# A change to a kernel

A Trainium2 kernel in raw Bass. Each change is traced through the code before it is run; then its result is given, and at the end why.

## The inputs

From the reference program:

~~~python
D_MODEL = 1024
BATCH = 1
SEQ = 256
DEPTH = 2
N_MIXERS = 2
EPS = 1e-6
ML_H = 4
ML_DV = 2 * D_MODEL // ML_H
ML_DQK = ML_DV // 2
ML_QK = ML_H * ML_DQK
ML_V = ML_H * ML_DV
ML_PROJ = 2 * ML_QK + 2 * ML_V + 2 * ML_H
ML_CHUNK = 64
CONV_K = 4
DA_DH = 64
DA_DV = 2 * DA_DH
DA_H = D_MODEL // DA_DV
DA_QK = DA_H * 2 * DA_DH
DA_PROJ = 2 * DA_QK + DA_H * DA_DV
DA_EPS = 1e-5
Q_BLOCK = 128
N_GROUPS = 4
EXPERTS_PER_GROUP = 8
N_EXPERTS = N_GROUPS * EXPERTS_PER_GROUP
TOP_K_IN_GROUP = 2
D_EXPERT = D_MODEL // 4
TOK_BLOCK = 128
kernel_name = 'hybrid_mlstm_diffattn_hmoe'
_drawn_inputs = setup_inputs
def setup_inputs(seed: int = 0) -> dict:
    key = jax.random.key(seed)
    ks = jax.random.split(key, 32)
    n_a = (DEPTH + 1) // 2
    n_b = DEPTH // 2
    D = D_MODEL
    def nrm(k, shape, scale):
        return jax.random.normal(k, shape, jnp.float32) * scale
    return {
        'x': nrm(ks[0], (BATCH, SEQ, D), 1.0),
        'norm_mix': 1.0 + nrm(ks[1], (DEPTH, D), 0.01),
        'norm_ffn': 1.0 + nrm(ks[2], (DEPTH, D), 0.01),
        'ml_w_in': nrm(ks[3], (n_a, D, ML_PROJ), D ** -0.5),
        'ml_conv': nrm(ks[4], (n_a, CONV_K, 2 * ML_QK), 0.5),
        'ml_b_i': nrm(ks[5], (n_a, ML_H), 0.1),
        'ml_b_f': jnp.linspace(3.0, 6.0, ML_H)[None, :] + nrm(ks[6], (n_a, ML_H), 0.01),
        'ml_norm': 1.0 + nrm(ks[7], (n_a, ML_V), 0.01),
        'ml_w_out': nrm(ks[8], (n_a, ML_V, D), ML_V ** -0.5),
        'da_w_in': nrm(ks[9], (n_b, D, DA_PROJ), D ** -0.5),
        'da_lq1': nrm(ks[10], (n_b, DA_DH), 0.1),
        'da_lk1': nrm(ks[11], (n_b, DA_DH), 0.1),
        'da_lq2': nrm(ks[12], (n_b, DA_DH), 0.1),
        'da_lk2': nrm(ks[13], (n_b, DA_DH), 0.1),
        'da_norm': 1.0 + nrm(ks[14], (n_b, DA_DV), 0.01),
        'da_w_out': nrm(ks[15], (n_b, DA_H * DA_DV, D), (DA_H * DA_DV) ** -0.5),
        'moe_w_group': nrm(ks[16], (DEPTH, D, N_GROUPS), D ** -0.5),
        'moe_b_group': nrm(ks[17], (DEPTH, N_GROUPS), 0.01),
        'moe_w_expert': nrm(ks[18], (DEPTH, D, N_EXPERTS), D ** -0.5),
        'moe_b_expert': nrm(ks[19], (DEPTH, N_EXPERTS), 0.01),
        'moe_w_gu': nrm(ks[20], (DEPTH, N_EXPERTS, D, 2 * D_EXPERT), D ** -0.5),
        'moe_w_down': nrm(ks[21], (DEPTH, N_EXPERTS, D_EXPERT, D), D_EXPERT ** -0.5),
        'final_norm': 1.0 + nrm(ks[22], (D,), 0.01),
    }
def setup_inputs(seed=0):
    import zlib
    import numpy as np
    out = dict(_drawn_inputs(seed))
    spreads = {}
    factors = {'ml_b_i': 64.0,
     'ml_norm': 12.755,
     'da_lq1': 6.59,
     'da_norm': 31.059,
     'moe_b_group': 26.403,
     'moe_b_expert': 10.792,
     'final_norm': 30.831,
     'norm_ffn': 6.371}
    for name, (base, spread) in spreads.items():
        noise = np.random.default_rng([zlib.crc32(name.encode()), seed]).standard_normal(out[name].shape)
        drawn = base * np.exp(spread * noise) if base else spread * noise
        out[name] = __import__('jax').numpy.asarray(drawn.astype(out[name].dtype))
    for name, factor in factors.items():
        out[name] = (out[name] * factor).astype(out[name].dtype)
    return out
~~~

## The kernel

This version passes the check below. Parts that the changes do not touch are left out, as marked.

~~~python
import math
from contextlib import ExitStack
import concourse.bass as bass
from concourse import mybir
F32 = mybir.dt.float32
F32R = mybir.dt.float32r
BF16 = mybir.dt.bfloat16
I32 = mybir.dt.int32
ALU = mybir.AluOpType
ACT = mybir.ActivationFunctionType
AX_X = mybir.AxisListType.X
P = 128
D = 1024
T = 256
NT = T // P
DC = D // P
EPS = 1e-6
HM = 4
DQK = 256
DV = 512
QC = 2 * HM * DQK // P
# ... lines 22 to 24 left out
HA = 8
# ... lines 26 to 29 left out
EG = 8
E = G * EG
F = D // 4
LOGITS = G + E
BIG = 1e30
LAMBDA_INIT = 0.8 - 0.6 * math.exp(-0.3 * 1)
UNIT = 2048
RING = 12
CH = 512
# ... lines 39 to 47 stand in the diff
W_TOP = 128
XS = NPOS + W_TOP
UE = 3
U_ML_IN = 24
U_ML_OUT = 8
U_MOE = UE * 47
U_DA_IN = 12
U_DA_OUT = 4
U0_ML_OUT = U_ML_IN
U0_MOE0 = U0_ML_OUT + U_ML_OUT
U0_DA_IN = U0_MOE0 + U_MOE
U0_DA_OUT = U0_DA_IN + U_DA_IN
U0_MOE1 = U0_DA_OUT + U_DA_OUT
U_ALL = U0_MOE1 + U_MOE
SPLIT0 = {"ml_in": 0, "ml_out": U_ML_IN}
SPLIT0["da_in"] = U_ML_IN + U_ML_OUT
SPLIT0["da_out"] = SPLIT0["da_in"] + U_DA_IN
# ... lines 65 to 71 left out
C_RANKED = N_KEPT
# ... lines 73 to 75 left out
def ranked_column(wide, base, rank):
    at = C_RANKED
    for w, b, lo, hi in COL_RUNS:
        if (w, b) == (wide, base) and lo <= rank < hi:
            return at + rank - lo
        at += hi - lo
# ... lines 82 to 98 left out
SLOT_COL = []
PARTS = []
LAST_PART = []
for _slot, (_kind, _k) in enumerate(SLOTS):
    if _kind == "kept":
        _own = [(KEPT_W, _k)]
    elif _kind == "over":
# ... lines 106 to 109 left out
    for _n, (_w, _col) in enumerate(_own):
# ... lines 111 to 113 left out
N_PART = len(PARTS)
COLS_MADE = 7 + P // KEPT_W + sum(1 + P // _w for _w, _, _, _ in COL_RUNS) + P // 32
OVER_PART = min(_n for _n, _part in enumerate(PARTS) if _part.col >= C_OVER)
RANK, CNT, CUM, LEFT, FROM, CAP, OVER, OVER_FROM, UNITS, BEFORE = range(1, 11)
C_CONV = 0
C_MLN = TAPS * QC
C_DAN = C_MLN + VC
N_COLS = C_DAN + 1
def program(nc, x, norm_mix, norm_ffn, ml_w_in, ml_conv, ml_b_i, ml_b_f, ml_norm, ml_w_out,
# ... lines 123 to 125 left out
    with ExitStack() as ctx:
# ... lines 127 to 130 left out
        ring = sb("ring", [P, RING, UNIT])
        xres = sb("xres", [P, NT, D])
        xTh = sb("xTh", [P, DC, T], F32R)
        xTl = sb("xTl", [P, DC, T], F32R)
        wh = sb("wh", [P, BUFS, CH], F32R)
        wl = sb("wl", [P, BUFS, CH], F32R)
        big = sb("big", [P, 12 * 1024])
        qkT = big[:, 0:QC * T].rearrange("p (c t) -> p c t", c=QC)
        v_sb = big[:, 4096:8192].rearrange("p (i v) -> p i v", i=NT)
        og = big[:, 8192:12288].rearrange("p (i v) -> p i v", i=NT)
        vA = big[:, 4096:6144].rearrange("p (i v) -> p i v", i=NT)
# ... lines 142 to 144 left out
        pos_row = big[:, 8960:8960 + 2 * T].rearrange("p (k t) -> p k t", k=2)
# ... lines 146 to 156 left out
        lgT = wk[0:LOGITS, 1536:1536 + T]
        gr = wk[0:HM, 0:8 * T].rearrange("h (r t) -> h r t", t=T)
        hitT = sb("hitT", [P, 2, T], F32R)
# ... lines 160 to 174 left out
        conv_u = sb("conv_u", [P, 2, T])
# ... lines 176 to 182 left out
        att_r = sb("att_r", [P, HA, 4])
        ones = sb("ones", [P, P])
        earlier = sb("earlier", [P, P])
# ... lines 186 to 197 left out
        xnh = xTh[:, :, :].rearrange("p c t -> p (c t)").rearrange("p (i d) -> p i d", i=NT)
        xnl = xTl[:, :, :].rearrange("p c t -> p (c t)").rearrange("p (i d) -> p i d", i=NT)
# ... lines 200 to 202 left out
        gT = wk[0:2 * HM, 2048:2048 + T]
# ... lines 204 to 214 left out
        ps = ctx.enter_context(nc.psum_tensor("ps", [P, 8, 512], F32))
        unit_loaded = [sem(f"unit_loaded{i}") for i in range(RING)]
        h_made = sem("h_made")
        l_made = sem("l_made")
        chunk_used = sem("chunk_used")
# ... lines 220 to 248 left out
        xl_ready = sem("xl_ready")
# ... lines 250 to 292 left out
        qk_ready = sem("qk_ready")
        vo_read = sem("vo_read")
# ... lines 295 to 327 left out
        wm_in = ml_w_in[0].rearrange("(p c) n -> p c n", c=DC)
        wd_in = da_w_in[0].rearrange("(p c) n -> p c n", c=DC)
        wm_out = ml_w_out[0].rearrange("(c p) n -> p c n", p=P)
        wd_out = da_w_out[0].rearrange("(c p) n -> p c n", p=P)
        def unit(u):
            return ring[:, u % RING, :]
        def unit_is_there(eng, u):
            eng.wait_ge(unit_loaded[u % RING], 16 * (u // RING + 1))
        block = ctx.enter_context(nc.Block())
        MIX = [("ml_in", 0, U_ML_IN), ("ml_out", U0_ML_OUT, U_ML_OUT), ("da_in", U0_DA_IN, U_DA_IN), ("da_out", U0_DA_OUT, U_DA_OUT)]
        def slot_free(sp, u):
            old = u - RING
            if old < 0:
                return
            for stage, u0, n in MIX:
                if u0 <= old < u0 + n:
                    sp.wait_ge(l_made, 4 * (SPLIT0[stage] + old - u0 + 1))
                    return
            layer = 0 if old < U0_DA_IN else 1
            slot, k = divmod(old - (U0_MOE0, U0_MOE1)[layer], UE)
            sp.wait_ge(gu_mm if k < 2 else y_mm, layer * N_PART + LAST_PART[slot] + 1)
        @block.sync
        def _(sp):
            def load(u, src, shape):
# ... lines 352 to 361 stand in the diff
            def moe(layer):
                gu = moe_w_gu[layer].rearrange("e (p c) f -> e p c f", c=DC)
                dn = moe_w_down[layer].rearrange("e (c p) n -> e p c n", c=2)
                u0 = (U0_MOE0, U0_MOE1)[layer]
                for slot, (kind, k) in enumerate(SLOTS):
                    if kind == "kept":
                        for j in range(UE):
                            src = gu[k, :, 4 * j:4 * j + 4, :] if j < 2 else dn[k, :, :, :]
                            load(u0 + UE * slot + j, src, src.shape[1])
                        continue
# ... lines 372 to 375 left out
                    at = SLOT_COL[slot]
                    e = sp.value_load(expert_of[0:1, at:at + 1], min_val=0, max_val=E - 1)
                    any_left = sp.value_load(used[0:1, at:at + 1], min_val=0, max_val=1)
                    for j in range(UE):
                        u = u0 + UE * slot + j
                        slot_free(sp, u)
                        src = gu[bass.ds(e, 1), :, 4 * j:4 * j + 4, :] if j < 2 else dn[bass.ds(e, 1), :, :, :]
                        sp.dma_start(unit(u).rearrange("p (c n) -> p c n", c=src.shape[2]),
                                     src.rearrange("e p c f -> p (e c) f"), cond=any_left).then_inc(unit_loaded[u % RING], 16)
# ... lines 385 to 387 left out
            sp.dma_start(w_gate[:], wm_in[:, :, U_ML_IN // 2 * 512:]).then_inc(w_gate_loaded, 16)
            load_in(0, wm_in, range(RING // 2))
            sp.dma_start(b_i[:], ml_b_i.rearrange("o h -> h o")).then_inc(consts_loaded, 16)
            sp.dma_start(b_f[:], ml_b_f.rearrange("o h -> h o")).then_inc(consts_loaded, 16)
            sp.dma_start(g_ffn[:], norm_ffn.rearrange("l (p c) -> p l c", c=DC)).then_inc(consts_loaded, 16)
            for layer in range(2):
                sp.dma_start(w_rout[:, layer, :, 0:G], moe_w_group[layer].rearrange("(p c) g -> p c g", c=DC)).then_inc(consts_loaded, 16)
                sp.dma_start(w_rout[:, layer, :, G:], moe_w_expert[layer].rearrange("(p c) g -> p c g", c=DC)).then_inc(consts_loaded, 16)
                for i in range(NT):
                    sp.dma_start(b_rout[:, layer, i, 0:G], moe_b_group[layer:layer + 1, :].to_broadcast([P, G])).then_inc(consts_loaded, 16)
# ... lines 398 to 407 stand in the diff
            sp.dma_start(ring[:, 0, 0:D], final_norm.rearrange("(o d) -> o d", o=1).to_broadcast([P, D])).then_inc(g_fin_loaded, 16)
            for i in range(NT):
                sp.wait_ge(out_ready, i + 1)
                sp.dma_start(out[0, i * P:(i + 1) * P, :], xn[:, i, :]).then_inc(out_stored, 16)
            sp.wait_ge(out_stored, 16 * NT)
        @block.gpsimd
        def _(pool):
            pool.dma_start(par_rows[C_CONV:C_MLN, :], ml_conv[0].rearrange("j (c p) -> (j c) p", p=P)).then_inc(par_loaded, 16)
            pool.dma_start(par_rows[C_MLN:C_DAN, :], ml_norm[0].rearrange("(c p) -> c p", p=P)).then_inc(par_loaded, 16)
# ... lines 417 to 459 left out
            at = 0
            for wide, base, lo, hi in COL_RUNS:
                table(nc.gpsimd.iota(rank_of[:, at:at + hi - lo], [[1, hi - lo]], base=lo, channel_multiplier=0,
                                     allow_small_or_imprecise_dtypes=True))
                for p0 in range(0, P, wide):
                    table(nc.gpsimd.iota(rel[p0:p0 + wide, C_RANKED + at:C_RANKED + at + hi - lo], [[0, hi - lo]], base=base + 1,
                                         channel_multiplier=1, allow_small_or_imprecise_dtypes=True))
                at += hi - lo
# ... lines 468 to 477 left out
        def _(act):
            warmed = [0]
            def warm(func):
                if warmed[0]:
                    act.wait_ge(act_warm, warmed[0])
                nc.scalar.activation(warm_out[:], warm_in[:], func).then_inc(act_warm, 1)
                warmed[0] += 1
            def norm(n):
                if n:
                    warm(ACT.Sqrt)
                for i in range(NT):
# ... lines 489 to 495 left out
                    nc.scalar.activation(st[:, 4 + i:5 + i], st[:, 2 + i:3 + i], ACT.Sqrt).then_inc(root_ready, 1)
            def evac_T(n, g_col):
                for c in range(DC):
                    act.wait_ge(xn_T, 4 * n + c // 2 + 1)
                    nc.scalar.mul(xTh[:, c, :], ps[:, 4 + c // 2, c % 2 * T:(c % 2 + 1) * T], g_col[:, c:c + 1]).then_inc(xh_ready, 1)
            def make_h(ch, c, src):
                if ch >= BUFS:
                    act.wait_ge(chunk_used, ch - (BUFS - 1))
                nc.scalar.copy(wh[:, c % BUFS, :], src).then_inc(h_made, 1)
            def first_h(u0, ch0, n=BUFS):
                unit_is_there(act, u0)
                for c in range(n):
                    make_h(ch0 + c, c, unit(u0)[:, c * CH:(c + 1) * CH])
            def output(u0, ch0, chunks, T0, n, g_cols):
                def pair(b):
                    act.wait_ge(y_T, T0 // 2 + b + 1)
                    for c in (2 * b, 2 * b + 1):
                        nc.scalar.mul(xTh[:, c % DC, :], ps[:, 4 + b % 4, c % 2 * T:(c % 2 + 1) * T], g_cols(c)).then_inc(yh_ready, 1)
                for b in range(4):
                    pair(b)
                for c in range(BUFS, 2 * chunks):
                    if c % 4 == 0:
                        unit_is_there(act, u0 + c // 4)
                    make_h(ch0 + c, c, unit(u0 + c // 4)[:, c % 4 * CH:(c % 4 + 1) * CH])
                    if c % 4 == 3 and c // 4 + 3 < chunks // 2:
                        pair(c // 4 + 3)
            def split_block(u0, ch0, nb, after, there=BUFS):
                for c in range(there if nb == 0 else 0, DC):
                    u = u0 + 2 * nb + c // 4
                    if c % 4 == 0:
                        unit_is_there(act, u)
                    make_h(ch0 + 8 * nb + c, c, unit(u)[:, c % 4 * CH:(c % 4 + 1) * CH])
                    if nb and c in AFTER:
                        after(nb - 1, AFTER.index(c))
            act.wait_ge(warm_ready, 1)
            warm(ACT.Sqrt)
# ... lines 532 to 535 left out
            def ml_after(nb, k):
                c = 4 * nb + k
                if nb < 4:
                    act.wait_ge(chunk_used, 8 * (nb + 1))
                    if c >= 2:
                        act.wait_ge(qk_ready, c - 1)
                    w = par[:, C_CONV + (TAPS - 1) * QC + c:C_CONV + (TAPS - 1) * QC + c + 1]
                    nc.scalar.mul(conv_u[:, c % 2, :], ps[:, c % 8, 0:T], w).then_inc(conv_tap, 1)
                if 0 < c <= QC:
                    act.wait_ge(conv_done, c)
                    nc.scalar.activation(qkT[:, c - 1, :], conv_u[:, (c - 1) % 2, :], ACT.Silu).then_inc(qk_ready, 1)
                if nb >= 4 and k % 2 == 0:
                    b, i = (nb - 4) % 4, k // 2
                    act.wait_ge(chunk_used, 8 * (nb + 1))
                    src = ps[:, (2 * b + i) % 8, :]
                    if nb < 8:
                        nc.scalar.copy(v_sb[:, i, b * DV:(b + 1) * DV], src).then_inc(vo_read, 1)
                    else:
                        nc.scalar.activation(og[:, i, b * DV:(b + 1) * DV], src, ACT.Sigmoid).then_inc(vo_read, 1)
# ... lines 555 to 568 left out
            warm(ACT.Exp)
# ... lines 570 to 576 left out
            first_h(U0_ML_OUT, 4 * SPLIT0["ml_out"])
            warm(ACT.Sqrt)
            for h in range(HM):
# ... lines 580 to 586 left out
                if h == HM - 2:
                    act.wait_ge(hms, 1)
                    nc.scalar.activation(st[:, 16:22], st[:, 8:14], ACT.Sqrt).then_inc(hroot, 1)
            act.wait_ge(hms, 2)
            nc.scalar.activation(st[:, 22:24], st[:, 14:16], ACT.Sqrt).then_inc(hroot, 1)
            output(U0_ML_OUT, 4 * SPLIT0["ml_out"], VC, 0, 0, lambda c: par[:, C_MLN + c:C_MLN + c + 1])
            def experts(layer):
                n0 = layer * N_PART
                def window(n):
# ... lines 596 to 602 left out
                    at = act.value_load(first_at[0:1, part.col:part.col + 1], min_val=0, max_val=XS - part.wide)
                    nc.scalar.copy(xw[:, n % 2, :, 0:part.wide], Xs[:, :, bass.ds(at, part.wide)]).then_inc(xw_ready, 1)
                def y_high(n):
                    part = PARTS[n]
                    act.wait_ge(y_mm, n0 + n + 1)
                    nc.scalar.copy(yh[:, 0:8 * part.wide], ps[:, 7, 0:8 * part.wide]).then_inc(yh_made, 1)
# ... lines 609 to 614 left out
                for n, part in enumerate(PARTS):
# ... lines 616 to 624 left out
            def moe(layer):
# ... lines 626 to 628 left out
                warm(ACT.Exp)
                act.wait_ge(log_mm, layer + 1)
                nc.scalar.copy(lgT, ps[0:LOGITS, 0, 0:T]).then_inc(lgT_ready, 1)
                nc.scalar.copy(xnh, xn).then_inc(xnh_ready, 1)
# ... lines 633 to 636 left out
                act.wait_ge(ediff, layer + 1)
                nc.scalar.activation(st[:, 28:30], st[:, 26:28], ACT.Exp).then_inc(eexp, 1)
                warm(ACT.Silu)
                for c in range(0, DC, 2):
                    act.wait_ge(gath_mm, DC * layer + c + 1)
                    nc.scalar.mul(Xs[:, c, 0:NPOS], ps[:, c, :], g_ffn[:, layer, c:c + 1]).then_inc(xs_act, 1)
                experts(layer)
            moe(0)
            norm(2)
# ... lines 646 to 659 stand in the diff
                if h >= 2:
                    act.wait_ge(aw_T, h - 1)
                for i in range(NT):
                    seg = slice(i * P, (2 * i + 1) * P)
                    for c in range(2):
                        k = 4 * b + 2 * i + c
                        nc.scalar.activation(ew[:, b, c, seg], ps[:, 2 * (1 - b) + c, seg], ACT.Exp,
                                             bias=st[:, 16 + k:17 + k], scale=DH ** -0.5,
                                             accum_out=st[:, 24 + k:25 + k]).then_inc(aex, 1)
            def keep_turned(h):
                act.wait_ge(aw_T, h + 1)
                nc.scalar.copy(awT[h], ps[:, 6, 0:384]).then_inc(awT_ready, 1)
            def head_squares(h):
                act.wait_ge(apv_read, h + 1)
                if h:
                    act.wait_ge(att_sq, h)
                for i in range(NT):
                    sq = nc.scalar.activation(conv_u[:, i, 0:DVA], og[:, i, h * DVA:(h + 1) * DVA], ACT.Square,
                                              accum_out=st[:, 40 + HA * i + h:41 + HA * i + h])
                sq.then_inc(att_sq, 1)
            def values_kept(b, i):
                act.wait_ge(chunk_used, 4 * SPLIT0["da_in"] + 8 * (b + 5))
                nc.scalar.copy(vA[:, i, b * 512:(b + 1) * 512], ps[:, 4 + i, :]).then_inc(vo_read, 1)
            def half_root(half):
# ... lines 684 to 725 stand in the diff
            output(U0_DA_OUT, 4 * SPLIT0["da_out"], HA, VC, 2, lambda c: lam_s[:, 6:7])
            moe(1)
            norm(4)
        @block.vector
        def _(dve):
            steps = [0]
            def done(ins):
                steps[0] += 1
                ins.then_inc(dve_step, 1)
# ... lines 735 to 747 left out
            def evac_T(n, g_col):
                for c in range(DC):
                    if c % 2 == 0:
                        dve.wait_ge(xh_ready, DC * n + c + 2)
                    nc.vector.scalar_tensor_tensor(out=xTl[:, c, :], in0=ps[:, 4 + c // 2, c % 2 * T:(c % 2 + 1) * T],
                                                   scalar=g_col[:, c:c + 1], in1=xTh[:, c, :].bitcast(F32),
                                                   op0=ALU.mult, op1=ALU.subtract).then_inc(xl_ready, 1)
            def make_l(ch, c, src):
                dve.wait_ge(h_made, ch + 1)
                b = c % BUFS
                nc.vector.tensor_tensor(wl[:, b, :], src, wh[:, b, :].bitcast(F32), ALU.subtract).then_inc(l_made, 1)
            def first_l(u0, ch0, n=BUFS):
                for c in range(n):
                    make_l(ch0 + c, c, unit(u0)[:, c * CH:(c + 1) * CH])
            def output(u0, ch0, chunks, T0, n, g_cols):
                def pair(b):
                    dve.wait_ge(yh_ready, T0 + 2 * b + 2)
                    for c in (2 * b, 2 * b + 1):
                        nc.vector.scalar_tensor_tensor(out=xTl[:, c % DC, :], in0=ps[:, 4 + b % 4, c % 2 * T:(c % 2 + 1) * T],
                                                       scalar=g_cols(c), in1=xTh[:, c % DC, :].bitcast(F32),
# ... lines 768 to 770 left out
                for c in range(BUFS, 2 * chunks):
                    make_l(ch0 + c, c, unit(u0 + c // 4)[:, c % 4 * CH:(c % 4 + 1) * CH])
                    if c % 4 == 3 and c // 4 + 3 < chunks // 2:
                        pair(c // 4 + 3)
                residual(n, chunk_used, ch0 + 2 * chunks)
            def split_block(u0, ch0, nb, after, there=BUFS):
                for c in range(there if nb == 0 else 0, DC):
                    make_l(ch0 + 8 * nb + c, c, unit(u0 + 2 * nb + c // 4)[:, c % 4 * CH:(c % 4 + 1) * CH])
                    if nb and c in AFTER:
                        after(nb - 1, AFTER.index(c))
# ... lines 781 to 803 left out
            nc.vector.tensor_copy(gT, ps[0:2 * HM, 7, 0:T]).then_inc(gates_copied, 1)
            def ml_after(nb, k):
# ... lines 806 to 809 left out
                src = ps[:, c % 8, 0:T]
                dve.wait_ge(conv_tap, c + 1)
                for tap in range(TAPS - 2, -1, -1):
                    lag = TAPS - 1 - tap
                    w = par[:, C_CONV + tap * QC + c:C_CONV + tap * QC + c + 1]
                    ins = nc.vector.scalar_tensor_tensor(out=u[:, lag:T], in0=src[:, 0:T - lag], scalar=w,
                                                         in1=u[:, lag:T], op0=ALU.mult, op1=ALU.add)
# ... lines 817 to 820 left out
            for nb in range(12):
# ... lines 822 to 833 left out
                if nb == 6:
                    dve.wait_ge(gates_sel, 1)
                    nc.vector.tensor_scalar(gr[:, 0, :], ps[0:HM, 7, 0:T], b_i[:, 0:1], None, ALU.add).then_inc(gates_read, 1)
                    nc.vector.tensor_scalar(gr[:, 4, :], ps[0:HM, 7, T:2 * T], b_f[:, 0:1], None, ALU.add).then_inc(gates_read, 1)
# ... lines 838 to 854 left out
            for h in range(HM):
                R = ps[:, h // 2, (h % 2) * T:(h % 2 + 1) * T]
                nc.vector.tensor_tensor(wT[:, h, 0:P], R[:, 0:P], neg_ts[:], ALU.add)
                nc.vector.tensor_copy(wT[:, h, P:T], R[:, P:T])
                nc.vector.tensor_tensor(wT[:, h, T:T + P], R[:, P:T], neg_ts[:], ALU.add).then_inc(dm_ready, 1)
            def head_out(h):
# ... lines 861 to 867 left out
                for i in range(NT):
                    sl = og[:, i, h * DV:(h + 1) * DV]
                    dve.wait_ge(vo_read, 8 + 2 * h + i + 1)
# ... lines 871 to 882 left out
            for h in range(HM):
# ... lines 884 to 889 left out
                if h == 1:
                    first_l(U0_ML_OUT, 4 * SPLIT0["ml_out"])
# ... lines 892 to 897 left out
            output(U0_ML_OUT, 4 * SPLIT0["ml_out"], VC, 0, 0, lambda c: par[:, C_MLN + c:C_MLN + c + 1])
            def per(k):
                return per_expert[:, k:k + 1]
            def columns(bank, layer, lo, hi, made, known):
                n, own = hi - lo, slice(lo, hi)
# ... lines 903 to 926 left out
            def experts(layer):
                n0 = layer * N_PART
                def a_turned(n):
# ... lines 930 to 934 left out
                    at = dve.value_load(first_at[0:1, part.col:part.col + 1], min_val=0, max_val=XS - part.wide)
                    dve.wait_ge(a_T, n0 + n + 1)
                    nc.vector.tensor_tensor(aT[:, :, 0:part.wide], ps[:, 6, 0:2 * part.wide].rearrange("p (k s) -> p k s", k=2),
                                            w_row[:, :, bass.ds(at, part.wide)].to_broadcast([P, 2, part.wide]), ALU.mult).then_inc(aT_ready, 1)
# ... lines 939 to 951 left out
                for n, part in enumerate(PARTS):
# ... lines 953 to 969 left out
            def moe(layer):
# ... lines 971 to 980 left out
                def first_max(dst, vals, mx, k, tmp):
# ... lines 982 to 984 left out
                    done(nc.vector.tensor_tensor(dst, tmp, st[:, 22:24].rearrange("p (i o) -> p i o", o=1).to_broadcast([P, NT, k]), ALU.is_equal))
# ... lines 986 to 1026 left out
                kept = slice(0, N_KEPT)
# ... lines 1028 to 1072 left out
            first_l(U0_DA_IN, 4 * SPLIT0["da_in"])
            evac_T(2, g_mix[:, 1, :])
            def maxima(h):
                k = 4 * (h % 2)
                dve.wait_ge(asc_mm, h + 1)
                for i in range(NT):
                    red = nc.vector.tensor_reduce(st[:, 8 + k + 2 * i:10 + k + 2 * i], ps[:, 2 - k // 2:4 - k // 2, i * P:(2 * i + 1) * P], AX_X, ALU.max)
                done(red)
                nc.vector.tensor_scalar(st[:, 16 + k:20 + k], st[:, 8 + k:12 + k], -DH ** -0.5, None, ALU.mult).then_inc(asc_max, 1)
            def combine(h):
                b = h % 2
                dve.wait_ge(aex, 4 * (h + 1))
                done(nc.vector.reciprocal(att_r[:, h, :], st[:, 24 + 4 * b:28 + 4 * b]))
                done(nc.vector.scalar_tensor_tensor(out=st[:, 56:58], in0=st[:, 24 + 4 * b:28 + 4 * b:2], scalar=lam_s[:, 5:6],
                                                    in1=att_r[:, h, 1:4:2], op0=ALU.mult, op1=ALU.mult))
                for i in range(NT):
                    seg = slice(i * P, (2 * i + 1) * P)
                    nc.vector.scalar_tensor_tensor(out=ew[:, b, 0, seg], in0=ew[:, b, 1, seg], scalar=st[:, 56 + i:57 + i], in1=ew[:, b, 0, seg],
                                                   op0=ALU.mult, op1=ALU.add).then_inc(aw_ready, 1)
                dve.wait_ge(aw_ready, 2 * h + 2)
            def head_out_att(h):
                dve.wait_ge(apv, h + 1)
                for i in range(NT):
                    mul = nc.vector.tensor_scalar(og[:, i, h * DVA:(h + 1) * DVA], ps[:, VALUE_BANK[h], i * P:(i + 1) * P],
                                                  att_r[:, h, 2 * i:2 * i + 1], None, ALU.mult)
                mul.then_inc(apv_read, 1)
            def half_squares(half):
                own = st[:, 40:56].rearrange("p (i h) -> p i h", i=NT)[:, :, half * HA // 2:(half + 1) * HA // 2]
                dve.wait_ge(att_sq, HA // 2 * (half + 1))
                nc.vector.tensor_scalar(own, own, 1.0 / DVA, DA_EPS, ALU.mult, ALU.add).then_inc(hms, 1)
            def half_out(half):
                own = st[:, 40:56].rearrange("p (i h) -> p i h", i=NT)[:, :, half * HA // 2:(half + 1) * HA // 2]
                dve.wait_ge(hroot, 3 + half)
                done(nc.vector.reciprocal(own, own))
                for i in range(NT):
# ... lines 1108 to 1137 stand in the diff
            moe(1)
            norm(4)
        @block.tensor
        def _(pe):
            def split_mm(dst, lhs, rhs, start, stop):
                pe.matmul(dst, lhs[0], rhs[0], start=start, stop=False)
                pe.matmul(dst, lhs[1], rhs[0], start=False, stop=False)
                return pe.matmul(dst, lhs[0], rhs[1], start=False, stop=stop)
            def input_T(n):
                if n:
                    pe.wait_ge(res_done, 4 * n)
                for i in range(NT):
                    pe.wait_ge(xn_ready, NT * n + i + 1)
                    for c in range(DC):
                        col = (c % 2) * T + i * P
# ... lines 1153 to 1160 left out
                if n == 0:
                    pe.wait_ge(xl_ready, DC)
            def x_tile(c, i):
                return xTh[:, c, i * P:(i + 1) * P], xTl[:, c, i * P:(i + 1) * P]
            def w_chunk(ch, cols=slice(0, CH)):
                return wh[:, ch % BUFS, cols], wl[:, ch % BUFS, cols]
            def project_T(ch0, nb, n):
                for c in range(DC):
                    if nb == 0:
                        pe.wait_ge(xl_ready, DC * n + c + 1)
                    ch = ch0 + 8 * nb + c
                    pe.wait_ge(l_made, ch + 1)
                    for cc in range(4):
                        mm = split_mm(ps[:, (nb % 2) * 4 + cc, 0:T], w_chunk(ch, slice(cc * P, (cc + 1) * P)),
                                      (xTh[:, c, :], xTl[:, c, :]), c == 0, c == DC - 1)
                    mm.then_inc(chunk_used, 1)
            def project(ch0, nb, bank):
                for c in range(DC):
                    ch = ch0 + 8 * nb + c
                    pe.wait_ge(l_made, ch + 1)
                    for i in range(NT):
                        mm = split_mm(ps[:, bank + i, :], x_tile(c, i), w_chunk(ch), c == 0, c == DC - 1)
                    mm.then_inc(chunk_used, 1)
            def output(ch0, chunks, T0, to_T, before):
                def pair(b):
                    if b >= 4:
                        pe.wait_ge(yl_ready, T0 + 2 * b - 6)
                    for c in (2 * b, 2 * b + 1):
                        before(c)
                        for i in range(NT):
                            mm = to_T(ps[:, 4 + b % 4, c % 2 * T + i * P:c % 2 * T + (i + 1) * P], c, i)
# ... lines 1192 to 1194 left out
                for c in range(chunks):
                    pe.wait_ge(yl_ready, T0 + c + 1)
                    for half in range(2):
                        ch = ch0 + 2 * c + half
                        pe.wait_ge(l_made, ch + 1)
                        for i in range(NT):
                            mm = split_mm(ps[:, 2 * i + half, :], x_tile(c % DC, i), w_chunk(ch), c == 0, c == chunks - 1)
                        mm.then_inc(chunk_used, 1)
# ... lines 1203 to 1207 left out
            for c in range(DC):
                mm = split_mm(ps[:, 7, 0:T], (wg_h[:, c, :], wg_l[:, c, :]), (xTh[:, c, :], xTl[:, c, :]), c == 0, c == DC - 1)
            mm.then_inc(gates_mm, 1)
            def gate_parts():
                pe.wait_ge(vo_read, 12)
                pe.wait_ge(gate_rows, 1)
                pe.wait_ge(gate_emt, 1)
                for i in range(NT):
                    for k, row in enumerate((5, 7)):
                        mm = pe.transpose(ps[:, 3, (2 * i + k) * HM:(2 * i + k + 1) * HM], gr[:, row, i * P:(i + 1) * P], ident[0:HM, 0:HM])
                mm.then_inc(gate_cols_mm, 1)
                for h in range(HM):
                    mm = pe.matmul(ps[:, h // 2, (h % 2) * T:(h % 2 + 1) * T], ident[0:HM, h:h + 1].to_broadcast([HM, P]), gr[:, 1, :], start=True, stop=True)
                mm.then_inc(rows_bcast, 1)
                pe.wait_ge(qk_ready, QC)
            def scores(h):
                if h >= 2:
                    pe.wait_ge(s_ready, h - 1)
                for s in range(2):
                    for c in range(2):
                        q, k = qkT[:, 2 * h + c, s * P:T], qkT[:, QC // 2 + 2 * h + c, s * P:(s + 1) * P]
                        mm = pe.matmul(ps[:, 2 + h % 2, s * T:s * T + T - s * P], k, q, start=(c == 0), stop=(c == 1))
                mm.then_inc(sc_mm, 1)
            for nb in range(12):
                if nb < 4:
# ... lines 1233 to 1236 left out
                    project_T(0, nb, 0)
                    continue
# ... lines 1239 to 1243 left out
                else:
                    pe.wait_ge(vo_read, 2 * (nb - 7))
# ... lines 1246 to 1248 left out
                if nb == 5:
                    pe.wait_ge(conv_done, 16)
                    for g in range(2):
                        mm = pe.matmul(ps[0:HM, 7, g * T:(g + 1) * T], ident[0:2 * HM, g * HM:(g + 1) * HM], gT, start=True, stop=True)
# ... lines 1253 to 1255 left out
            for h in range(HM):
                if h + 1 < HM:
                    scores(h + 1)
                if h < 2:
                    pe.wait_ge(vo_read, 14 + 2 * h)
# ... lines 1261 to 1263 left out
                for i in range(NT):
                    for s in range(i + 1):
                        lhs = sT[:, h % 2, (i + s) * P:(i + s + 1) * P]
                        pe.matmul(ps[:, h % 2, i:i + 1], lhs, ones[:, 0:1], start=(s == 0), stop=(s == i))
                for i in range(NT):
                    for s in range(i + 1):
                        lhs = sT[:, h % 2, (i + s) * P:(i + s + 1) * P]
                        mm = pe.matmul(ps[:, 4 + 2 * (h % 2) + i, :], lhs, v_sb[:, s, h * DV:(h + 1) * DV], start=(s == 0), stop=(s == i))
# ... lines 1272 to 1277 left out
            def ml_to_T(dst, c, i):
                return pe.matmul(dst, og[:, i, c * P:(c + 1) * P], diag[:, c // 4, i, :], start=True, stop=True)
            output(4 * SPLIT0["ml_out"], VC, 0, ml_to_T, ml_before)
            def experts(layer):
                n0, u0 = layer * N_PART, (U0_MOE0, U0_MOE1)[layer]
                opened = set()
                def gate_up(n):
# ... lines 1285 to 1287 left out
                    for c in range(DC):
                        u = u0 + UE * part.slot + c // 4
                        if part.first and c % 4 == 0:
                            unit_is_there(pe, u)
                        cols = unit(u)[:, c % 4 * CH:(c % 4 + 1) * CH]
# ... lines 1293 to 1313 left out
                def put(n):
# ... lines 1315 to 1318 left out
                    for i in range(NT):
                        for y in (yh, yl):
                            for sub in range(w // 32):
                                for r in range(P // w):
                                    q = r * (w // 32) + sub
                                    mm = pe.matmul(ps[:, q, i * 256:(i + 1) * 256], hitT[w * r:w * (r + 1), n % 2, i * P:(i + 1) * P],
                                                   y[w * r:w * (r + 1), sub * 256:(sub + 1) * 256], start=(q not in opened),
                                                   stop=(n == N_PART - 1 and y is yl), tile_position=(w * r, 0), skip_group_check=True)
                                    opened.add(q)
                    mm.then_inc(put_mm, 1)
                def down(n):
                    part = PARTS[n]
                    w = part.wide
                    u = u0 + UE * part.slot + 2
# ... lines 1333 to 1337 left out
                    for k in range(2):
                        for r in range(P // w):
                            cols = unit(u)[:, k * D + r * 8 * w:k * D + (r + 1) * 8 * w]
# ... lines 1341 to 1373 left out
            def moe(layer):
                input_T(2 * layer + 1)
                pe.wait_ge(small_split, 2 + layer)
                for c in range(DC):
                    pe.wait_ge(xl_ready, DC * (2 * layer + 1) + c + 1)
                    mm = split_mm(ps[:, 0, 0:T], (wr_h[:, c, :], wr_l[:, c, :]), (xTh[:, c, :], xTl[:, c, :]), c == 0, c == DC - 1)
# ... lines 1380 to 1406 left out
                pe.wait_ge(xs_act, 4 * layer + 2)
                for k in range(2):
                    for i in range(NT):
                        mm = pe.matmul(ps[:, 2, k * T + i * P:k * T + (i + 1) * P], st[:, 56 + 2 * k + i:57 + 2 * k + i].to_broadcast([P, P]), ident[:],
                                       start=True, stop=True)
                mm.then_inc(pos_mm, 1)
                pe.wait_ge(xs_act, 4 * layer + 4)
                pe.wait_ge(xs_dve, 4 * layer + 4)
                experts(layer)
# ... lines 1416 to 1422 stand in the diff
                    for c in range(2):
                        bank = ps[:, 2 - 2 * (h % 2) + c, :]
                        lo, hi = i * P, (2 * i + 1) * P
                        part = slice(c * DH, (c + 1) * DH)
                        pe.matmul(bank[:, lo:hi], qkT[part, h, i * P:(i + 1) * P], qkT[part, HA + h, 0:(i + 1) * P],
                                  start=True, stop=False, skip_group_check=True)
                        mm = pe.matmul(bank[:, hi - P:hi], ident_b[:], neg_qk[:], start=False, stop=True, skip_group_check=True)
                mm.then_inc(asc_mm, 1)
            def turn_probs(h):
# ... lines 1432 to 1439 stand in the diff
            def values(h):
                pe.wait_ge(awT_ready, h + 1)
                if 0 < h and VALUE_BANK[h] == VALUE_BANK[h - 1]:
                    pe.wait_ge(apv_read, h)
                for i in range(NT):
                    for s in range(i + 1):
# ... lines 1446 to 1457 stand in the diff
                if g in TURN_AT:
# ... lines 1459 to 1478 stand in the diff
                values(h)
            def da_before(c):
                if c % (HA // 2) == 0:
                    pe.wait_ge(y_ready, 2 * HM + (2 if c == 0 else 4))
            output(4 * SPLIT0["da_out"], HA, VC, lambda dst, c, i: pe.transpose(dst, og[:, i, c * P:(c + 1) * P], ident[:]), da_before)
            moe(1)
CONSTS = 16 * (3 + 2 * 6 + 4)
_INS = ['x', 'norm_mix', 'norm_ffn', 'ml_w_in', 'ml_conv', 'ml_b_i', 'ml_b_f', 'ml_norm', 'ml_w_out',
        'da_w_in', 'da_lq1', 'da_lk1', 'da_lq2', 'da_lk2', 'da_norm', 'da_w_out',
        'moe_w_group', 'moe_b_group', 'moe_w_expert', 'moe_b_expert', 'moe_w_gu', 'moe_w_down', 'final_norm']
def kernel(**inputs):
# ... lines 1490 to 1498 left out
    args.append(nc.dram_tensor("out_0_dram", (1, T, D), F32, kind="ExternalOutput").ap())
# ... lines 1500 to 1502 left out
~~~

## The check

Each version is built for the chip and then run in the instruction-level simulator with its race detector on. The run must end, and the outputs must be finite and agree with the reference within bounds. A version can fail by a data race, a semaphore race, a deadlock, NaN or inf, wrong values, a read of memory that it has not written, or a refusal by the build. The simulator fills memory that was never written with NaN and refuses most reads of bytes that still belong to an earlier tile.

## Change 1, to the kernel above

~~~diff
--- before.py
+++ after.py
@@ -39,9 +39,11 @@
 BUFS = 4
 ML_FIRST = 2
 AFTER = (2, 4, 6, 7)
-SCORES_AT = (3, 6, 8, 11, 13, 16, 18, 20)
-TURN_AT = (9, 10, 11, 13, 16, 18, 20, 23)
-VALUES_AT = (17, 19, 21, 22)
+DA_BLOCKS = (0, 2, 1, 3, 4, 5)
+QK_BANK = (0, 2, 4, 4)
+SCORES_AT = (3, 8, 12, 16, 18, 21, 24, 26)
+TURN_AT = (8, 12, 16, 18, 21, 24, 26, 29)
+VALUES_AT = (25, 27, 28, 30)
 VALUE_BANK = (7, 7, 7, 7, 7, 0, 1, 2)
 AHEAD = 3
 NPOS = 2 * T
@@ -352,10 +354,10 @@
                 slot_free(sp, u)
                 dst = unit(u).rearrange("p (c n) -> p c n", c=shape)
                 sp.dma_start(dst, src).then_inc(unit_loaded[u % RING], 16)
-            def load_in(u0, w, blocks):
-                for nb in blocks:
+            def load_in(u0, w, blocks, u_block=0):
+                for n, nb in enumerate(blocks):
                     for k in range(2):
-                        load(u0 + 2 * nb + k, w[:, 4 * k:4 * k + 4, nb * CH:(nb + 1) * CH], 4)
+                        load(u0 + 2 * (u_block + n) + k, w[:, 4 * k:4 * k + 4, nb * CH:(nb + 1) * CH], 4)
             def load_out(u0, w, units):
                 for k in range(units):
                     load(u0 + k, w[:, 2 * k:2 * k + 2, :], 2)
@@ -398,10 +400,10 @@
                     sp.dma_start(b_rout[:, layer, i, G:], moe_b_expert[layer:layer + 1, :].to_broadcast([P, E])).then_inc(consts_loaded, 16)
             for n, src in enumerate((da_lq1, da_lk1, da_lq2, da_lk2)):
                 sp.dma_start(lam_in[:, n, :], src.to_broadcast([P, DH])).then_inc(consts_loaded, 16)
-            load_in(0, wm_in, range(RING // 2, U_ML_IN // 2))
+            load_in(0, wm_in, range(RING // 2, U_ML_IN // 2), RING // 2)
             load_out(U0_ML_OUT, wm_out, U_ML_OUT)
             moe(0)
-            load_in(U0_DA_IN, wd_in, range(U_DA_IN // 2))
+            load_in(U0_DA_IN, wd_in, DA_BLOCKS)
             load_out(U0_DA_OUT, wd_out, U_DA_OUT)
             moe(1)
             sp.wait_ge(res_done, 16)
@@ -646,14 +648,8 @@
             first_h(U0_DA_IN, 4 * SPLIT0["da_in"])
             evac_T(2, g_mix[:, 1, :])
             def da_after(nb, k):
-                if nb < 4:
-                    c = 4 * nb + k
-                    act.wait_ge(chunk_used, 4 * SPLIT0["da_in"] + 8 * (nb + 1))
-                    nc.scalar.copy(qkT[:, c, :], ps[:, c % 8, 0:T]).then_inc(qk_ready, 1)
-                elif k % 2 == 0:
-                    b, i = nb - 4, k // 2
-                    act.wait_ge(chunk_used, 4 * SPLIT0["da_in"] + 8 * (nb + 1))
-                    nc.scalar.copy(vA[:, i, b * 512:(b + 1) * 512], ps[:, 4 * b + i, :]).then_inc(vo_read, 1)
+                act.wait_ge(chunk_used, 4 * SPLIT0["da_in"] + 8 * (nb + 1))
+                nc.scalar.copy(qkT[:, 4 * DA_BLOCKS[nb] + k, :], ps[:, QK_BANK[nb] + k // 2, k % 2 * T:(k % 2 + 1) * T]).then_inc(qk_ready, 1)
             def exps(h):
                 b = h % 2
                 act.wait_ge(asc_max, h + 1)
@@ -684,42 +680,36 @@
                 act.wait_ge(hms, 3 + half)
                 own = st[:, 40:56].rearrange("p (i h) -> p i h", i=NT)[:, :, half * HA // 2:(half + 1) * HA // 2]
                 nc.scalar.activation(own, own, ACT.Sqrt).then_inc(hroot, 1)
-            for nb in range(3):
+            for nb in range(2):
                 split_block(U0_DA_IN, 4 * SPLIT0["da_in"], nb, da_after)
             warm(ACT.Exp)
-            for g in range(24):
-                nb, c = 3 + g // 8, g % 8
+            for g in range(32):
+                nb, c = 2 + g // 8, g % 8
                 u = U0_DA_IN + 2 * nb + c // 4
                 if c % 4 == 0:
                     unit_is_there(act, u)
                 make_h(4 * SPLIT0["da_in"] + 8 * nb + c, c, unit(u)[:, c % 4 * CH:(c % 4 + 1) * CH])
-                if g == 3:
+                at = g - AHEAD
+                if at in (0, 8, 16):
                     for k in range(4):
-                        da_after(2, k)
-                at = g - AHEAD
-                if at == 8:
-                    for k in range(4):
-                        da_after(3, k)
-                if at == 16:
+                        da_after(1 + at // 8, k)
+                if at == 24:
                     for i in range(NT):
                         values_kept(0, i)
-                if at in TURN_AT and TURN_AT.index(at) < HA - 2:
+                if at in TURN_AT:
                     keep_turned(TURN_AT.index(at))
-                if at == 9:
-                    exps(2)
-                elif at in SCORES_AT and at != 8:
+                if at in SCORES_AT:
                     exps(SCORES_AT.index(at))
-                if at in VALUES_AT[:2]:
-                    head_squares(VALUES_AT.index(at))
-            keep_turned(6)
+                if at in SCORES_AT[6:]:
+                    head_squares(SCORES_AT.index(at) - 6)
             head_squares(2)
+            keep_turned(7)
             head_squares(3)
-            keep_turned(7)
-            warm(ACT.Sqrt)
-            half_root(0)
             first_h(U0_DA_OUT, 4 * SPLIT0["da_out"], 3)
             values_kept(1, 0)
             make_h(4 * SPLIT0["da_out"] + 3, 3, unit(U0_DA_OUT)[:, 3 * CH:4 * CH])
+            warm(ACT.Sqrt)
+            half_root(0)
             for h in range(4, HA):
                 head_squares(h)
             half_root(1)
@@ -1108,30 +1098,30 @@
                     o = og[:, i, half * HA // 2 * DVA:(half + 1) * HA // 2 * DVA].rearrange("p (h v) -> p h v", h=HA // 2)
                     r = st[:, 40 + HA * i + half * HA // 2:40 + HA * i + (half + 1) * HA // 2].rearrange("p (h o) -> p h o", o=1)
                     nc.vector.tensor_tensor(o, o, r.to_broadcast([P, HA // 2, DVA]), ALU.mult).then_inc(y_ready, 1)
-            for nb in range(3):
+            for nb in range(2):
                 split_block(U0_DA_IN, 4 * SPLIT0["da_in"], nb, lambda nb, k: None)
-            for g in range(24):
-                nb, c = 3 + g // 8, g % 8
+            for g in range(32):
+                nb, c = 2 + g // 8, g % 8
                 make_l(4 * SPLIT0["da_in"] + 8 * nb + c, c, unit(U0_DA_IN + 2 * nb + c // 4)[:, c % 4 * CH:(c % 4 + 1) * CH])
                 at = g - AHEAD
                 if at in SCORES_AT:
-                    maxima(SCORES_AT.index(at))
-                    if at != 8:
-                        combine(SCORES_AT.index(at))
-                if at == 9:
-                    combine(2)
-                if at in VALUES_AT[:2]:
-                    head_out_att(VALUES_AT.index(at))
+                    h = SCORES_AT.index(at)
+                    maxima(h)
+                    if h >= 6:
+                        head_out_att(h - 6)
+                    combine(h)
             head_out_att(2)
             head_out_att(3)
             half_squares(0)
             first_l(U0_DA_OUT, 4 * SPLIT0["da_out"], 3)
             dve.wait_ge(chunk_used, 4 * SPLIT0["da_in"] + 8 * 6)
             nc.vector.tensor_copy(vA[:, 1, 512:1024], ps[:, 5, :]).then_inc(vo_read, 1)
+            make_l(4 * SPLIT0["da_out"] + 3, 3, unit(U0_DA_OUT)[:, 3 * CH:4 * CH])
+            head_out_att(4)
+            head_out_att(5)
             half_out(0)
-            make_l(4 * SPLIT0["da_out"] + 3, 3, unit(U0_DA_OUT)[:, 3 * CH:4 * CH])
-            for h in range(4, HA):
-                head_out_att(h)
+            head_out_att(6)
+            head_out_att(7)
             half_squares(1)
             half_out(1)
             output(U0_DA_OUT, 4 * SPLIT0["da_out"], HA, VC, 2, lambda c: lam_s[:, 6:7])
@@ -1416,7 +1406,7 @@
             moe(0)
             input_T(2)
             def a_scores(h):
-                pe.wait_ge(qk_ready, QC + max(12, HA + h + 1))
+                pe.wait_ge(qk_ready, QC + 8 + 8 * (h // 4))
                 if h >= 2:
                     pe.wait_ge(aex, 4 * (h - 1))
                 for i in range(NT):
@@ -1432,8 +1422,6 @@
                 pe.wait_ge(aw_ready, 2 * h + 2)
                 if h:
                     pe.wait_ge(awT_ready, h)
-                else:
-                    pe.wait_ge(qk_ready, QC + 15)
                 for n in range(3):
                     mm = pe.transpose(ps[:, 6, n * P:(n + 1) * P], ew[:, h % 2, 0, n * P:(n + 1) * P], ident[:])
                 mm.then_inc(aw_T, 1)
@@ -1446,12 +1434,23 @@
                         mm = pe.matmul(ps[:, VALUE_BANK[h], i * P:(i + 1) * P], awT[h][:, (i + s) * P:(i + s + 1) * P],
                                        vA[:, s, h * DVA:(h + 1) * DVA], start=(s == 0), stop=(s == i))
                 mm.then_inc(apv, 1)
-            for nb in range(3):
-                if nb == 2:
-                    pe.wait_ge(qk_ready, QC + 4)
-                project_T(4 * SPLIT0["da_in"], nb, 2)
-            for g in range(24):
-                nb, c = 3 + g // 8, g % 8
+            def project_half_banks(nb, c):
+                ch = 4 * SPLIT0["da_in"] + 8 * nb + c
+                if nb == 0:
+                    pe.wait_ge(xl_ready, DC * 2 + c + 1)
+                pe.wait_ge(l_made, ch + 1)
+                for cc in range(4):
+                    dst = ps[:, QK_BANK[nb] + cc // 2, cc % 2 * T:(cc % 2 + 1) * T]
+                    lhs = w_chunk(ch, slice(cc * P, (cc + 1) * P))
+                    pe.matmul(dst, lhs[0], xTh[:, c, :], start=(c == 0 and cc % 2 == 0), stop=False, skip_group_check=True)
+                    pe.matmul(dst, lhs[1], xTh[:, c, :], start=False, stop=False, skip_group_check=True)
+                    mm = pe.matmul(dst, lhs[0], xTl[:, c, :], start=False, stop=(c == DC - 1), skip_group_check=True)
+                mm.then_inc(chunk_used, 1)
+            for nb in range(2):
+                for c in range(DC):
+                    project_half_banks(nb, c)
+            for g in range(32):
+                nb, c = 2 + g // 8, g % 8
                 ch = 4 * SPLIT0["da_in"] + 8 * nb + c
                 if g in SCORES_AT:
                     a_scores(SCORES_AT.index(g))
@@ -1459,20 +1458,16 @@
                     turn_probs(TURN_AT.index(g))
                 if g in VALUES_AT:
                     values(VALUES_AT.index(g))
-                if g == 0:
-                    pe.wait_ge(qk_ready, QC + 8)
-                if g == 8:
-                    pe.wait_ge(qk_ready, QC + 14)
-                if g == 16:
+                if g in (8, 16):
+                    pe.wait_ge(qk_ready, QC + 8 + g // 2)
+                if g == 24:
                     pe.wait_ge(vo_read, 18)
+                if g < 16:
+                    project_half_banks(nb, c)
+                    continue
                 pe.wait_ge(l_made, ch + 1)
-                if g < 8:
-                    for cc in range(4):
-                        mm = split_mm(ps[:, 4 + cc, 0:T], w_chunk(ch, slice(cc * P, (cc + 1) * P)),
-                                      (xTh[:, c, :], xTl[:, c, :]), c == 0, c == DC - 1)
-                else:
-                    for i in range(NT):
-                        mm = split_mm(ps[:, 4 + i, :], x_tile(c, i), w_chunk(ch), c == 0, c == DC - 1)
+                for i in range(NT):
+                    mm = split_mm(ps[:, 4 + i, :], x_tile(c, i), w_chunk(ch), c == 0, c == DC - 1)
                 mm.then_inc(chunk_used, 1)
             pe.wait_ge(vo_read, 20)
             for h in range(4, HA):
~~~

### Trace

1. Hunks in order.
- Constants: `DA_BLOCKS`, `QK_BANK` added; the three schedules now span 32 trips.
- `load_in`: ring unit comes from the loop position, column block from the block number; both later calls changed.
- ACT: `da_after` reads half banks and writes `qkT[:, 4 * DA_BLOCKS[nb] + k, :]`; 2 `split_block` calls, 32 trips; `warm(ACT.Sqrt)` and `half_root(0)` move later.
- DVE: same split; `maxima`, `head_out_att`, `combine` per score slot; heads 4, 5 precede `half_out(0)`.
- PE: the `a_scores` wait changes, `turn_probs(0)` loses its `qk_ready` wait, `project_half_banks` is added, and waits move to g = 8, 16, 24.

2. Do the weights land where they are consumed? The first call uses blocks 0..5 with `u_block=0`, so units 0..11. The second uses `range(6, 12)` with `u_block` 6: units 12..23, as before. DA loads block 0 to units 0,1; block 2 to 2,3; block 1 to 4,5; 3, 4, 5 follow. Consumers use `U0_DA_IN + 2 * nb + c // 4`. `da_after` places nb=0,1,2,3 at qkT 0, 8, 4, 12, so q heads 0-3, k heads 0-3, q heads 4-7, k heads 4-7. Column blocks 4 and 5 stay the value blocks. `slot_free` counts l_made in unit order, which is still the order of use.

3. Does sharing a bank between two groups break accumulation? The Trainium skill's PSUM page says a start clears the whole bank's bits, and a later group must not start again in that bank while the first is still open. At c=0, cc=0 starts bank QK_BANK[nb] and writes columns 0:256. Then cc=1 has `start=False` and finds clear bits in 256:512, so it overwrites. cc=2,3 do this in the next bank. At c=1..7 nothing starts, so both halves add. Each output covers all 128 partitions, within one bank. The evacuation index `QK_BANK[nb] + k // 2, k % 2 * T` equals the written index for cc=k.

4. Bank reuse, with B = 4 * SPLIT0["da_in"].
- nb=0 writes banks 0,1 and nb=1 banks 2,3; `input_T(2)` waited res_done 8. The old nb=0 used banks 0..3 as well.
- nb=2 (g=0..7) writes banks 4,5, which evac_T read. PE has waited xl_ready DC*2+8 by c=7 of nb=0, and DVE had waited xh_ready, so both readers are done. This also frees 6 and 7.
- nb=3 starts at g=8 after qk_ready QC+12, posted by `da_after(2, 3)`. Values start at g=16 after QC+16. At g=24, vo_read 18 covers both copies of value block 0.
- Scores 0 take banks 2,3 and scores 1 banks 0,1, both after QC+8, so nb=0 and nb=1 are evacuated. Heads 4..7 wait for QC+16.
- Was the removed `QC + 15` wait needed? It guarded bank 6 when nb=3 used banks 4..7. Bank 6 is no longer projected into.

5. Can the three engines block? Before trip g, PE has issued base count B+16+g in chunk_used. ACT's make_h for trip g' needs B+16+g'-3. So PE at g may depend on ACT and DVE up to g+3.
- g=3: a_scores(0) needs ACT's `da_after(1)` at trip 3, which needs chunk_used B+16. Met.
- g=8: scores 1; turn 0 needs aw_ready 2 from trip 6; QC+12 comes from ACT trip 11, whose make_h needs B+24. Met. ACT does da_after(2) before keep_turned(0) and exps(1).
- g=12: turn 1 needs combine(1) from trip 11, which needs scores 1.
- g=16: scores 3 and turn 2 (combine 2, trip 15); QC+16 from trip 19 needs B+32. Met.
- g=18: scores 4 needs aex 12; turn 3 needs aw_ready 8 from trip 19, whose exps(3) needs scores 3, already issued at 16.
- g=21: turn 4 uses trip 21. g=24: turn 5 uses trip 24; vo_read 18 uses ACT trip 27, where values_kept comes first.

6. Does head_out_att before combine close a cycle? At trip 27 DVE does maxima(6), head_out_att(0), combine(6). The middle waits apv 1 from values(0) at PE g=25, which needs only awT_ready 1 and vo_read 18. PE's turn 6 at g=26 needs combine(6), later than g=25. At trip 29, head_out_att(1) waits apv 2 from g=27; values(1) waits apv_read 1. values(2) at g=28 waits apv_read 2 from trip 29, which needs B+42. Turn 7 at g=29 waits aw_ready 16, from combine(7) in that trip, with exps(7) needing aw_T 6. Each resolves.
- g=30: values(3) waits apv_read 3, from head_out_att(2) after DVE's loop. DVE's last make_l needs ACT's make_h at chunk B+47, which needs B+44; PE is at B+46. Met.

7. Tail. ACT: head_squares(2), keep_turned(7), head_squares(3), three high chunks (chunk_used B+45..47), values_kept(1,0) at B+48, the fourth chunk at B+48, then half_root(0). DVE: outputs 2, 3, half_squares(0) after att_sq 4, three lows, bank 5 copy, fourth low, outputs 4 and 5, half_out(0) on hroot 3. PE's values(4) waits vo_read 20, which ACT and DVE post before any wait on values(4). half_root(0) waits hms 3, already posted. Heads 4..7 then alternate forward only. half_out(0) touches heads 0..3, whose squares are finished by att_sq 4.
- values(5), (6), (7) write banks 0, 1, 2 without an apv_read wait. Scores 7 and 6 were read before aw_ready 16, awaited by turn 7. Closed.

8. Do st and ew survive? exps(h) waits aw_T h-1, so turn(h-2) has read that ew half. maxima(h) follows combine(h-2), which waited aex 4*(h-1), so bias and maxima of that parity are dead. exps(h) overwrites st[24..] only after asc_max h+1, posted after combine(h-2). a_scores(h) waits aex 4*(h-1), which covers DVE's read through asc_max.

9. Table sets: Square and Copy run under Exp for heads 0..3, as before; half_root(0) follows the Sqrt warm. Heads 4..7 square under Sqrt, as before. The Sqrt warm moved ahead of no Exp.

10. Do the awT buffers tolerate the new timing? Their definition is left out. keep_turned(0) now precedes da_after(3), and keep_turned(6) now runs in trip 29, before values(3). An overlap with qkT or between heads would matter; no printed line shows one. From head 2 on, each turn still follows the scores of the next head. Likewise qkT 8..11 are written one block sooner, but after input_T(2) and the MoE residual have finished.

11. Weighing: every printed ordering closes. The riskiest new access is the second half-bank group that accumulates without its own start; it closes with `start=(c == 0 and cc % 2 == 0)`. The second is bank 4/5 reuse at g=8 and 16, closed by `pe.wait_ge(qk_ready, QC + 8 + g // 2)`. The residual doubt is the unseen placement of awT. The forecast is that this version will pass.

Verdict before the run: it passes the check (chance of passing: 85 in 100).

### Result

The version passed the check. It also gave the right result on a Trainium2 chip.

## Why change 1 passed

A near version failed with a data race:

~~~text
PsumBankConflict: PSUM bank conflict (core 0): PE WRITE(ps) and the earlier DVE READ(ps) both use PSUM bank 4, partitions 0-31, and nothing orders them: the earlier instruction is DVE instruction #650 and engine PE is only synchronized with DVE instructions through #649.
[cut]
~~~

From that version to this one:

~~~diff
--- before.py
+++ after.py
@@ -41,5 +41,5 @@
 AFTER = (2, 4, 6, 7)
 DA_BLOCKS = (0, 2, 1, 3, 4, 5)
-QK_BANK = (4, 6, 4, 4)
+QK_BANK = (0, 2, 4, 4)
 SCORES_AT = (3, 8, 12, 16, 18, 21, 24, 26)
 TURN_AT = (8, 12, 16, 18, 21, 24, 26, 29)
@@ -1459,6 +1459,6 @@
                 if g in VALUES_AT:
                     values(VALUES_AT.index(g))
-                if g in (0, 8, 16):
-                    pe.wait_ge(qk_ready, QC + (4, 12, 16)[g // 8])
+                if g in (8, 16):
+                    pe.wait_ge(qk_ready, QC + 8 + g // 2)
                 if g == 24:
                     pe.wait_ge(vo_read, 18)
~~~

The easiest place to break is the first projection after `evac_T(2, ...)`. DVE reads `ps[:, 4 + c // 2, ...]`, so bank 4 is read at c = 0 and again at c = 1. PE enters `project_half_banks(0, 0)` after `pe.wait_ge(xl_ready, DC * 2 + c + 1)`, value 17, which covers only the c = 0 read.

In the near version `QK_BANK = (4, 6, 4, 4)` made that first matmul write bank 4. The message names a PE write and DVE instruction #650, with PE synchronized only through #649. Those are likely the c = 1 and c = 0 evacuations. The halves are different columns, but the PSUM page says a conflict goes by bank and quadrant, not by address.

`QK_BANK = (0, 2, 4, 4)` sends nb = 0 to banks 0 and 1, and nb = 1 to banks 2 and 3. `evac_T` does not read these, and `res_done` 8 in `input_T(2)` frees them from the earlier residual. Bank 4 is first projected into at g = 0. By then PE has waited for `xl_ready` 24 at c = 7 of nb = 0, so all eight DVE reads are done. Later reuse at g = 8 and 16 waits for `qk_ready` QC + 12 and QC + 16. The two halves of a bank accumulate correctly because only `cc % 2 == 0` at c = 0 starts.

The trace in hindsight. The forecast was right. Step 4 decided it: nb = 0 and nb = 1 stay in banks 0 to 3, and PE has waited for `xl_ready` DC*2+8 before nb = 2 touches banks 4 and 5. Step 3 closed the shared-bank accumulation by the rule of the PSUM page. Step 11 ranked bank 4/5 reuse at g = 8 and 16 but not the first entry into bank 4 after `evac_T`, which is at g = 0 here and was at nb = 0, c = 0 in the near version, where its hazard lay; step 4 had closed the entry at g = 0. Step 10 rested on the left-out definition of `awT`; the pass shows no fault there in the simulator, and the chip's right result agrees.

To carry over. When a change moves a projection into PSUM banks that another engine is still evacuating, count the reads of each whole bank against the wait before the first write, since a per-chunk wait may cover only one of the two reads of a bank that is read in halves.
